# A change to a kernel

A Trainium2 kernel in Tile. Each change is traced through the code before it is run; then its result is given, and at the end why.

## The inputs

From the reference program:

~~~python
D_MODEL = 2048
BATCH = 1
SEQ = 1024
DEPTH = 1
CHUNK = 64
EPS = 1e-6
D_A = D_MODEL // 2
A_HEADS = 8
A_DK = D_A // A_HEADS
A_DV = D_A // A_HEADS
D_B = D_MODEL // 2
CONV_W = 3
N_BRANCH = 2
IN_SIZES = (D_A, D_A, D_A, D_A, D_B, D_B, D_B, D_B)
IN_COLS = sum(IN_SIZES)
kernel_name = "hgrn2_shortconv_gated_hybrid"
_drawn_inputs = setup_inputs
def setup_inputs(seed: int = 0) -> dict:
    key = jax.random.key(seed)
    ks = jax.random.split(key, 16)
    f32 = jnp.float32
    nrm = lambda k, shape, scale: (jax.random.normal(k, shape, f32) * scale)
    return {
        "x": nrm(ks[0], (BATCH, SEQ, D_MODEL), 1.0),
        "c": nrm(ks[1], (BATCH, D_MODEL), 1.0),
        "w_ada": nrm(ks[2], (DEPTH, D_MODEL, 3 * D_MODEL), D_MODEL ** -0.5),
        "b_ada": nrm(ks[3], (DEPTH, 3 * D_MODEL), 0.02),
        "g_pre": 1.0 + nrm(ks[4], (DEPTH, D_MODEL), 0.02),
        "w_in": nrm(ks[5], (DEPTH, D_MODEL, IN_COLS), D_MODEL ** -0.5),
        "lb_logits": nrm(ks[6], (DEPTH + 1, D_A), 0.1),
        "g_head_a": 1.0 + nrm(ks[7], (DEPTH, A_DV), 0.02),
        "conv_w": nrm(ks[8], (DEPTH, CONV_W, D_B), CONV_W ** -0.5),
        "conv_b": nrm(ks[9], (DEPTH, D_B), 0.02),
        "w_up_a": nrm(ks[10], (DEPTH, D_A, D_MODEL), D_A ** -0.5),
        "w_up_b": nrm(ks[11], (DEPTH, D_B, D_MODEL), D_B ** -0.5),
        "w_merge": nrm(ks[12], (DEPTH, D_MODEL, N_BRANCH * D_MODEL), D_MODEL ** -0.5),
        "b_merge": nrm(ks[13], (DEPTH, N_BRANCH * D_MODEL), 0.02),
        "w_o": nrm(ks[14], (DEPTH, D_MODEL, D_MODEL), D_MODEL ** -0.5),
        "g_post": 1.0 + nrm(ks[15], (DEPTH, D_MODEL), 0.02),
    }
def setup_inputs(seed=0):
    import zlib
    import numpy as np
    out = dict(_drawn_inputs(seed))
    spreads = {}
    factors = {'g_pre': 3.018,
     'lb_logits': 3.998,
     'g_head_a': 64.0,
     'conv_b': 37.842,
     'b_merge': 8.0,
     'g_post': 14.766}
    for name, (base, spread) in spreads.items():
        noise = np.random.default_rng([zlib.crc32(name.encode()), seed]).standard_normal(out[name].shape)
        drawn = base * np.exp(spread * noise) if base else spread * noise
        out[name] = __import__('jax').numpy.asarray(drawn.astype(out[name].dtype))
    for name, factor in factors.items():
        out[name] = (out[name] * factor).astype(out[name].dtype)
    return out
~~~

## The kernel

This version passes the check below.

~~~python
from contextlib import ExitStack
import concourse.bass as bass
import concourse.tile as tile
from concourse import mybir
from concourse.masks import make_identity
from concourse._compat import with_exitstack
F32 = mybir.dt.float32
F32R = mybir.dt.float32r
U8 = mybir.dt.uint8
AF = mybir.ActivationFunctionType
ALU = mybir.AluOpType
AX = mybir.AxisListType
P = 128
S = 1024
D = 2048
KT = D // P
HS = 512
NH = 8
CH = 64
EPS = 1e-6
@with_exitstack
def tile_hgrn2_shortconv_block(
    ctx: ExitStack,
    tc: tile.TileContext,
    x, c, w_ada, b_ada, g_pre, w_in, lb_logits, g_head_a, conv_w, conv_b,
    w_up_a, w_up_b, w_merge, b_merge, w_o, g_post, out,
):
    nc = tc.nc
    mult, add, sub = ALU.mult, ALU.add, ALU.subtract
    x = x[0]
    out = out[0]
    w_ada_v = w_ada[0].rearrange("(k p) (t e) -> p k t e", p=P, t=3)
    halves_v = lambda w: w[0].rearrange("(g two p) e -> p two g e", p=P, two=2)
    w_in_v, w_merge_v = halves_v(w_in), halves_v(w_merge)
    w_up_a_v, w_up_b_v = halves_v(w_up_a), halves_v(w_up_b)
    w_o_v = w_o[0].rearrange("(g two p) (q c e) -> p two g q c e", p=P, two=2, q=2, c=2)
    const = ctx.enter_context(tc.tile_pool(name="const", bufs=1))
    wp = ctx.enter_context(tc.tile_pool(name="wp", bufs=2))
    big = ctx.enter_context(tc.tile_pool(name="big", bufs=38, side="right"))
    dram = ctx.enter_context(tc.tile_pool(name="dram", bufs=1, space=bass.MemoryType.DRAM))
    psum = ctx.enter_context(tc.tile_pool(name="psum", bufs=4, space=bass.MemoryType.PSUM))
    NU = 48
    u_scr = [dram.tile([P, 3, HS], F32, name=f"u_scr{i}") for i in range(NU)]
    s_scr = [dram.tile([P, 2, S], F32, name=f"s_scr{i}") for i in range(NU)]
    hb_scr = [[dram.tile([P, S], F32, name=f"hb_scr{p}_{g}") for g in range(8)] for p in range(3)]
    y_scr = [dram.tile([P, S], F32, name=f"y_scr{i}") for i in range(16)]
    g_scr = [dram.tile([P, S], F32, name=f"g_scr{i}") for i in range(32)]
    pb_scr = [dram.tile([P, S], F32, name=f"pb_scr{i}") for i in range(16)]
    m_scr = [dram.tile([P, S], F32, name=f"m_scr{i}") for i in range(16)]
    t2_scr = [dram.tile([P, S], F32, name=f"t2_scr{i}") for i in range(8)]
    gg_scr = dram.tile([P, D], F32, name="gg_scr")
    def ps(tag, name):
        return psum.tile([P, HS], F32, tag=tag, name=name)
    def bigt(dt, name):
        return big.tile([P, S], dt, tag="big", name=name)
    def pair(name):
        return big.tile([P, 2, HS], F32R, tag="big", name=name)
    ident = const.tile([P, P], F32, name="ident")
    make_identity(nc, ident)
    rows_c = const.tile([16, P], F32, name="rows_c")
    nc.scalar.dma_start(out=rows_c, in_=c[0].rearrange("(n p) -> n p", p=P))
    rows_a = const.tile([80, P], F32, name="rows_a")
    rows_b = const.tile([49, P], F32, name="rows_b")
    b_rows = b_ada[0].rearrange("(n p) -> n p", p=P)
    nc.gpsimd.dma_start(out=rows_a[0:16], in_=g_pre[0].rearrange("(n p) -> n p", p=P))
    nc.gpsimd.dma_start(out=rows_a[16:48], in_=b_rows[0:32])
    nc.gpsimd.dma_start(out=rows_a[48:80], in_=b_merge[0].rearrange("(n p) -> n p", p=P))
    nc.gpsimd.dma_start(out=rows_b[0:24], in_=conv_w[0].rearrange("j (n p) -> (j n) p", p=P))
    nc.gpsimd.dma_start(out=rows_b[24:32], in_=conv_b[0].rearrange("(n p) -> n p", p=P))
    nc.gpsimd.dma_start(out=rows_b[32:48], in_=lb_logits.rearrange("r (n p) -> (r n) p", p=P))
    nc.gpsimd.dma_start(out=rows_b[48:49], in_=g_head_a)
    eps_t = const.tile([P, 1], F32, name="eps_t")
    nc.vector.memset(eps_t, EPS)
    ones = const.tile([P, P], F32, name="ones")
    nc.vector.memset(ones, 1.0)
    pc = ps("aux", "pc")
    nc.tensor.transpose(out=pc[:, 0:16], in_=rows_c, identity=ident[0:16, 0:16])
    c_act = const.tile([P, 16], F32, name="c_act")
    nc.scalar.activation(out=c_act, in_=pc[:, 0:16], func=AF.Exp, scale=-1.0)
    nc.vector.tensor_scalar(out=c_act, in0=c_act, scalar1=1.0, scalar2=None, op0=add)
    nc.vector.reciprocal(out=c_act, in_=c_act)
    nc.vector.tensor_mul(out=c_act, in0=pc[:, 0:16], in1=c_act)
    cols = const.tile([P, 80 + 49], F32, name="cols")
    nc.tensor.transpose(out=pc[:, 16:96], in_=rows_a, identity=ident[0:80, 0:80])
    nc.tensor.transpose(out=pc[:, 96:145], in_=rows_b, identity=ident[0:49, 0:49])
    nc.vector.tensor_copy(out=cols, in_=pc[:, 16:145])
    gpre_c = cols[:, 0:16]
    bshift_c = cols[:, 16:32]
    bscale_c = cols[:, 32:48]
    bm_c = cols[:, 48:80]
    cw_c = cols[:, 80:104]
    cb_c = cols[:, 104:112]
    gh_c = cols[:, 128:129]
    ones_r = const.tile([P, P], F32R, name="ones_r")
    nc.vector.tensor_copy(out=ones_r, in_=ones)
    ss = const.tile([P, 8, 2], F32, name="ss")
    rr = const.tile([P, 8], F32, name="rr")
    lo_h, hi_h = slice(0, HS), slice(HS, S)
    halves = [lo_h, hi_h]
    def mm3(o, ah, al, bh, bl, first, last):
        nc.tensor.matmul(o, ah, bh, start=first, stop=False, skip_group_check=True)
        nc.tensor.matmul(o, ah, bl, start=False, stop=False, skip_group_check=True)
        nc.tensor.matmul(o, al, bh, start=False, stop=last, skip_group_check=True)
    def split_w(raw, shape=(8, P), out_t=None):
        if out_t is None:
            out_t = [wp.tile([P, *shape], F32R, tag=t, name=t) for t in ("w_hi", "w_lo")]
        hi, lo = out_t
        nc.scalar.copy(out=hi, in_=raw)
        nc.vector.tensor_sub(out=lo, in0=raw, in1=hi.bitcast(F32))
        return hi, lo
    def split_h(t, raw, eng):
        eng(out=t[:, 0], in_=raw)
        nc.vector.tensor_sub(out=t[:, 1], in0=raw, in1=t[:, 0].bitcast(F32))
    STAGES = ("p1", "p6", "p2", "p7", "p5", "p4", "p3")
    def factor(stage, he, ho, tmp):
        b11, b12, b21, b22 = he[:, lo_h], he[:, hi_h], ho[:, lo_h], ho[:, hi_h]
        v = nc.vector
        if stage == "p1":
            return b11
        if stage == "p6":
            v.tensor_sub(out=b11, in0=b12, in1=b11)
            t = tmp()
            v.tensor_sub(out=t, in0=b22, in1=b11)
            v.tensor_sub(out=b12, in0=b22, in1=b12)
            return t
        if stage == "p2":
            return b21
        if stage == "p7":
            return b12
        if stage == "p5":
            return b11
        if stage == "p4":
            t = tmp()
            v.tensor_sub(out=t, in0=b22, in1=b11)
            v.tensor_sub(out=b21, in0=t, in1=b21)
            return b21
        return b22
    def product(o, w, f, more=False):
        n = len(f)
        for g in range(n):
            mm3(o, w[0][:, g], w[1][:, g], f[g][:, 0], f[g][:, 1], g == 0 and not more, g == n - 1)
    ph_pool = tc.tile_pool(name="ph0", bufs=2)
    ph = ph_pool.__enter__()
    xrow = [[None] * 2 for _ in range(8)]
    xT = [None] * KT
    def load_x(si):
        for q in range(2):
            t = bigt(F32, f"x_{si}_{q}")
            nc.sync.dma_start(out=t, in_=x[si * P:(si + 1) * P, q * S:(q + 1) * S])
            xrow[si][q] = t
    def norm_x(si):
        for q in range(2):
            xq = xrow[si][q]
            junk = wp.tile([P, S], F32, tag="raw", name="junk", bufs=5)
            if q:
                nc.scalar.activation(out=junk, in_=xq, func=AF.Square, accum_out=ss[:, si, q:q + 1])
            else:
                nc.vector.scalar_tensor_tensor(out=junk, in0=xq, scalar=1.0, in1=xq, op0=mult, op1=mult, accum_out=ss[:, si, q:q + 1])
        rs = rr[:, si:si + 1]
        nc.vector.tensor_add(out=rs, in0=ss[:, si, 0:1], in1=ss[:, si, 1:2])
        nc.scalar.activation(out=rs, in_=rs, func=AF.Sqrt, scale=1.0 / D, bias=eps_t)
        nc.vector.reciprocal(out=rs, in_=rs)
        if si % 2:
            nc.vector.tensor_scalar(out=xrow[si][1], in0=xrow[si][1], scalar1=rs, scalar2=None, op0=mult)
        else:
            nc.scalar.activation(out=xrow[si][1], in_=xrow[si][1], func=AF.Copy, scale=rs)
        nc.gpsimd.tensor_scalar(out=xrow[si][0], in0=xrow[si][0], scalar1=rs, scalar2=0.0, op0=mult, op1=add)
    def transpose_x(hf):
        for k in range(KT):
            p = ps("mm", "px")
            for st in range(4):
                nc.tensor.transpose(out=p[:, st * P:(st + 1) * P],
                                    in_=xrow[hf * 4 + st][k // 8][:, (k % 8) * P:(k % 8 + 1) * P], identity=ident)
            if hf == 0:
                xT[k] = bigt(F32, f"xT_{k}")
            if k % 2:
                nc.vector.tensor_copy(out=xT[k][:, halves[hf]], in_=p)
            else:
                nc.scalar.copy(out=xT[k][:, halves[hf]], in_=p)
    a_c = const.tile([P, 16], F32, name="a_c")
    sh_c = const.tile([P, 16], F32, name="sh_c")
    blocks = [(t, q) for q in range(4) for t in (1, 0)]
    on_vector = (1, 4)
    def ada_block(n):
        t, q = blocks[n]
        on_v = n in on_vector
        row = ph.tile([P, HS], F32, tag="row", name="row")
        if not on_v:
            prow = ps("aux", "prow")
        for k in range(0, KT, 2):
            raw = ph.tile([P, 2, HS], F32, tag="ada", name="ada_raw", bufs=4)
            nc.sync.dma_start(out=raw, in_=w_ada_v[:, k:k + 2, t, q * HS:(q + 1) * HS])
            for j in (k, k + 1):
                sc = c_act[:, j:j + 1]
                if not on_v:
                    nc.tensor.matmul(prow[0:1, :], sc, raw[:, j - k, :], start=(j == 0), stop=(j == KT - 1))
                elif j == 0:
                    nc.vector.tensor_scalar(out=row, in0=raw[:, 0, :], scalar1=sc, scalar2=None, op0=mult)
                else:
                    nc.vector.scalar_tensor_tensor(out=row, in0=raw[:, j - k, :], scalar=sc, in1=row, op0=mult, op1=add)
        if not on_v:
            nc.vector.tensor_copy(out=row[0:1, :], in_=prow[0:1, :])
        pa = ps("aux", "pa")
        for b in range(4):
            bs = slice(b * P, (b + 1) * P)
            n_p = P if on_v else 1
            nc.tensor.matmul(pa[:, b:b + 1], row[0:n_p, bs], ones[0:n_p, 0:1], start=(b == 0), stop=(b == 3), skip_group_check=True)
        k4 = slice(4 * q, 4 * q + 4)
        if t == 1:
            nc.vector.tensor_add(out=a_c[:, k4], in0=pa[:, 0:4], in1=bscale_c[:, k4])
            nc.vector.scalar_tensor_tensor(out=a_c[:, k4], in0=a_c[:, k4], scalar=1.0, in1=gpre_c[:, k4], op0=add, op1=mult)
        else:
            nc.vector.tensor_add(out=sh_c[:, k4], in0=pa[:, 0:4], in1=bshift_c[:, k4])
    fa = {s: [None] * 8 for s in STAGES}
    def factors_h(g):
        for k in (2 * g, 2 * g + 1):
            nc.scalar.activation(out=xT[k], in_=xT[k], func=AF.Identity, scale=a_c[:, k:k + 1], bias=sh_c[:, k:k + 1])
        tmp = lambda: ph.tile([P, HS], F32, tag="t", name="t2")
        for s in STAGES:
            raw = factor(s, xT[2 * g], xT[2 * g + 1], tmp)
            t = pair(f"f{s}_{g}")
            if s in ("p5", "p4", "p3"):
                split_h(t, raw, nc.gpsimd.tensor_copy)
                nc.gpsimd.dma_start(out=hb_scr[("p5", "p4", "p3").index(s)][g], in_=t.rearrange("p a b -> p (a b)").bitcast(F32))
            else:
                split_h(t, raw, nc.scalar.copy)
                fa[s][g] = t
    for si in range(8):
        load_x(si)
    for si in range(4):
        norm_x(si)
    transpose_x(0)
    ada_block(0)
    for si in range(4, 8):
        norm_x(si)
    transpose_x(1)
    ada_block(1)
    for q in range(4):
        if q:
            ada_block(2 * q)
            ada_block(2 * q + 1)
        factors_h(2 * q)
        factors_h(2 * q + 1)
    ph_pool.__exit__(None, None, None)
    ph_pool = tc.tile_pool(name="ph1", bufs=1, reuse_waits="tile")
    ph = ph_pool.__enter__()
    units = [(w_in_v, (2 * j) * 1024 + i * P, (2 * j + 1) * 1024 + i * P) for i in range(NH) for j in range(4)]
    units += [(w_merge_v, 256 * m, 256 * m + P) for m in range(16)]
    def load_q(view, par, e0):
        raw = wp.tile([P, 8, P], F32, tag="raw", name="w_raw", bufs=5)
        nc.sync.dma_start(out=raw, in_=view[:, par, :, e0:e0 + P])
        return raw
    def unit_a(u):
        view, e1, e2 = units[u]
        a11, a21 = load_q(view, 0, e1), load_q(view, 0, e2)
        a22, a12 = load_q(view, 1, e2), load_q(view, 1, e1)
        o = ph.tile([P, 3, HS], F32, tag="o", name="o", bufs=2)
        s1, s2, s4 = (ph.tile([P, 8, P], F32, tag=f"s{n}", name=f"s{n}") for n in (1, 2, 4))
        px, py = ps("mm", "px"), ps("mm", "py")
        product(px, split_w(a11), fa["p1"])
        nc.vector.tensor_add(out=s1, in0=a21, in1=a22)
        nc.vector.tensor_sub(out=s2, in0=s1, in1=a11)
        nc.gpsimd.dma_start(out=s_scr[u][:, 0], in_=s1.rearrange("p a b -> p (a b)"))
        nc.scalar.copy(out=o[:, 2], in_=px)
        product(py, split_w(s2), fa["p6"])
        nc.vector.tensor_add(out=o[:, 1], in0=o[:, 2], in1=py)
        nc.vector.tensor_sub(out=s4, in0=a12, in1=s2)
        nc.gpsimd.dma_start(out=s_scr[u][:, 1], in_=s4.rearrange("p a b -> p (a b)"))
        product(px, split_w(a12), fa["p2"], more=True)
        nc.scalar.copy(out=o[:, 0], in_=px)
        nc.vector.tensor_sub(out=a21, in0=a11, in1=a21)
        product(py, split_w(a21), fa["p7"], more=True)
        nc.vector.tensor_add(out=o[:, 2], in0=o[:, 2], in1=py)
        nc.gpsimd.dma_start(out=u_scr[u], in_=o)
    gacc = [None]
    def gate_step(n):
        eb, kq = n // 8, n % 8
        raw = bigt(F32, "ga_raw").rearrange("p (k e) -> p k e", k=2)
        nc.sync.dma_start(out=raw, in_=w_ada_v[:, 2 * kq:2 * kq + 2, 2, eb * HS:(eb + 1) * HS])
        if kq == 0:
            gacc[0] = bigt(F32, "gacc")
        acc = gacc[0][:, lo_h]
        for j in range(2):
            k = 2 * kq + j
            if k == 0:
                nc.vector.tensor_scalar(out=acc, in0=raw[:, 0, :], scalar1=c_act[:, 0:1], scalar2=None, op0=mult)
            else:
                nc.vector.scalar_tensor_tensor(out=acc, in0=raw[:, j, :], scalar=c_act[:, k:k + 1], in1=acc, op0=mult, op1=add)
        if kq == 7:
            pg = ps("aux", "pg")
            nc.tensor.matmul(pg, ones, acc, start=True, stop=True)
            bg = bigt(F32, "bg")
            e0 = eb * HS
            nc.gpsimd.dma_start(out=bg[:, lo_h], in_=b_ada[:, 2 * D + e0:2 * D + e0 + HS].to_broadcast([P, HS]))
            nc.gpsimd.dma_start(out=bg[:, hi_h], in_=g_post[:, e0:e0 + HS].to_broadcast([P, HS]))
            gg = gacc[0][:, hi_h]
            nc.vector.tensor_add(out=gg, in0=pg, in1=bg[:, lo_h])
            nc.vector.tensor_mul(out=gg, in0=gg, in1=bg[:, hi_h])
            nc.gpsimd.dma_start(out=gg_scr[:, e0:e0 + HS], in_=gg)
    for u in range(NU):
        unit_a(u)
        if u >= 4 and u < 36:
            gate_step(u - 4)
    ph_pool.__exit__(None, None, None)
    ph_pool = tc.tile_pool(name="ph2", bufs=1, reuse_waits="tile")
    ph = ph_pool.__enter__()
    fb = {s: [None] * 8 for s in ("p5", "p4", "p3")}
    for n, s in enumerate(("p5", "p4", "p3")):
        for g in range(8):
            fb[s][g] = pair(f"f{s}_{g}")
            nc.gpsimd.dma_start(out=fb[s][g].rearrange("p a b -> p (a b)").bitcast(F32), in_=hb_scr[n][g])
    d_ring = []
    d_n = [0]
    def d_tile():
        if len(d_ring) < 6:
            d_ring.append(bigt(F32, f"d{len(d_ring)}"))
        t = d_ring[d_n[0] % 6]
        d_n[0] += 1
        return t
    def unit_b(u):
        view, e1, e2 = units[u]
        s1, s4 = (wp.tile([P, 8, P], F32, tag="raw", name="s_raw", bufs=5) for _ in range(2))
        nc.sync.dma_start(out=s1.rearrange("p a b -> p (a b)"), in_=s_scr[u][:, 0])
        a22 = load_q(view, 1, e2)
        d1, d2 = d_tile(), d_tile()
        nc.sync.dma_start(out=d2[:, lo_h], in_=u_scr[u][:, 2])
        nc.sync.dma_start(out=s4.rearrange("p a b -> p (a b)"), in_=s_scr[u][:, 1])
        nc.sync.dma_start(out=d1.rearrange("p (a b) -> p a b", a=2), in_=u_scr[u][:, 0:2])
        pz, pw = ps("mm", "pz"), ps("mm", "pw")
        product(pz, split_w(s1), fb["p5"])
        nc.vector.tensor_add(out=d2[:, hi_h], in0=d2[:, lo_h], in1=pz)
        product(pw, split_w(a22), fb["p4"])
        nc.vector.tensor_sub(out=d2[:, lo_h], in0=d2[:, lo_h], in1=pw)
        product(pz, split_w(s4), fb["p3"], more=True)
        nc.vector.tensor_add(out=d1[:, hi_h], in0=d1[:, hi_h], in1=pz)
        return d1, d2
    scan_m = ph.tile([P, HS], F32, name="scan_m")
    nc.vector.memset(scan_m, 1.0)
    nc.vector.memset(scan_m.rearrange("p (c t) -> p c t", t=CH)[:, :, 0:1], 0.0)
    cmask_f = ph.tile([P, P], F32, name="cmask_f")
    nc.gpsimd.memset(cmask_f, 1.0)
    nc.gpsimd.affine_select(
        out=cmask_f, in_=cmask_f, pattern=[[1, P]], compare_op=ALU.is_ge,
        fill=0.0, base=0, channel_multiplier=-1,
    )
    cmask = ph.tile([P, 4, P], U8, name="cmask")
    for j in range(4):
        nc.vector.tensor_copy(out=cmask[:, j, :], in_=cmask_f)
    sc_buf = [ph.tile([P, 4, P], F32, name=f"sc_buf{i}") for i in range(2)]
    for t in sc_buf:
        nc.gpsimd.memset(t, 0.0)
    lbt = const.tile([P, 6, 8], F32, name="lbt")
    noml = const.tile([P, 8], F32, name="noml")
    lb_c, oml_c = lbt[:, 4, :], lbt[:, 5, :]
    l0, l1 = cols[:, 112:120], cols[:, 120:128]
    nc.vector.tensor_max(lbt[:, 0, :], l0, l1)
    nc.vector.tensor_sub(lbt[:, 1, :], l0, lbt[:, 0, :])
    nc.vector.tensor_sub(lbt[:, 2, :], l1, lbt[:, 0, :])
    nc.scalar.activation(out=lbt[:, 1:3, :], in_=lbt[:, 1:3, :], func=AF.Exp)
    nc.vector.tensor_add(lbt[:, 3, :], lbt[:, 1, :], lbt[:, 2, :])
    nc.vector.reciprocal(out=lbt[:, 3, :], in_=lbt[:, 3, :])
    nc.vector.tensor_mul(lbt[:, 4, :], lbt[:, 1, :], lbt[:, 3, :])
    nc.vector.tensor_scalar(out=lbt[:, 5, :], in0=lbt[:, 4, :], scalar1=-1.0, scalar2=1.0, op0=mult, op1=add)
    nc.vector.tensor_scalar(out=noml, in0=lbt[:, 5, :], scalar1=-1.0, scalar2=None, op0=mult)
    slots = {}
    def wide(tag):
        if tag not in slots:
            slots[tag] = bigt(F32, tag)
        return slots[tag]
    def small(name, dt=F32):
        return ph.tile([P, HS], dt, tag="m", name=name, bufs=5)
    class Head:
        def __init__(self, hd):
            self.hd = hd
        def f(self, sig):
            hd = self.hd
            nc.scalar.activation(out=sig, in_=sig, func=AF.Sigmoid)
            lf, b, e1, e2, e3 = wide("lf"), wide("b"), wide("e1"), wide("e2"), wide("e3")
            dec = ph.tile([P, S // CH, 1], F32, tag="dec", name="dec")
            nc.scalar.activation(out=lf, in_=sig, func=AF.Ln, scale=oml_c[:, hd:hd + 1], bias=lb_c[:, hd:hd + 1])
            nc.vector.tensor_scalar(out=sig, in0=sig, scalar1=noml[:, hd:hd + 1], scalar2=oml_c[:, hd:hd + 1], op0=mult, op1=add)
            for hs in halves:
                nc.vector.tensor_tensor_scan(out=b[:, hs], data0=scan_m, data1=lf[:, hs], initial=0.0, op0=mult, op1=add)
            b3, e23, e33 = (t.rearrange("p (c t) -> p c t", t=CH) for t in (b, e2, e3))
            nch = S // CH
            nc.vector.tensor_sub(out=e33, in0=b3[:, :, CH - 1:CH].to_broadcast([P, nch, CH]), in1=b3)
            nc.vector.tensor_sub(out=e23, in0=b3, in1=b3[:, :, CH // 2 - 1:CH // 2].to_broadcast([P, nch, CH]))
            nc.scalar.activation(out=e3, in_=e3, func=AF.Exp)
            nc.scalar.activation(out=e1, in_=e2, func=AF.Exp)
            nc.scalar.activation(out=e2, in_=e2, func=AF.Exp, scale=-1.0)
            nc.scalar.activation(out=b, in_=b, func=AF.Exp)
            nc.vector.tensor_mul(out=e3, in0=e3, in1=sig)
            nc.vector.tensor_mul(out=e2, in0=e2, in1=sig)
            nc.gpsimd.tensor_copy(out=dec, in_=b3[:, :, CH - 1:CH])
            d2 = dec.rearrange("p (b two) x -> p b two x", two=2)
            decp = ph.tile([P, S // P, 1], F32, tag="decp", name="decp")
            nc.gpsimd.tensor_mul(out=decp, in0=d2[:, :, 0], in1=d2[:, :, 1])
            self.e1, self.e2, self.e3, self.eb, self.dec, self.decp = e1, e2, e3, b, d2, decp
        def q(self, src):
            for t in (self.e1, self.eb):
                nc.vector.tensor_mul(out=t, in0=t, in1=src)
        def flip(self, dst, src):
            for hf in range(2):
                p = ps("aux", "pk")
                for j in range(4):
                    nc.tensor.transpose(out=p[:, j * P:(j + 1) * P], in_=src[:, hf * HS + j * P:hf * HS + (j + 1) * P], identity=ident)
                nc.scalar.copy(out=dst[:, halves[hf]], in_=p)
        def k_nat(self):
            self.flip(self.e3, self.e3)
        def v(self, src):
            self.vn = wide("vn")
            self.flip(self.vn, src)
        def z(self, src):
            self.zs = wide("zs")
            nc.scalar.activation(out=self.zs, in_=src, func=AF.Sigmoid)
            nc.vector.tensor_mul(out=self.zs, in0=self.zs, in1=src)
        def scores(self):
            px = [ps("aux", "sc0"), ps("aux", "sc1")]
            for blk in range(8):
                hf, c0 = blk // 4, (blk % 4) * P
                t0, t1 = slice(blk * P, blk * P + CH), slice(blk * P + CH, blk * P + P)
                lo, up = px[hf][0:CH], px[1 - hf][CH:P]
                first, last = blk % 4 == 0, blk % 4 == 3
                nc.tensor.matmul(lo[:, c0:c0 + CH], self.e2[:, t0], self.e1[:, t0], start=first, stop=False, skip_group_check=True)
                nc.tensor.matmul(up[:, c0 + CH:c0 + P], self.e2[:, t1], self.e1[:, t1], start=first, stop=last, skip_group_check=True)
                nc.tensor.matmul(lo[:, c0 + CH:c0 + P], self.e3[:, t0], self.eb[:, t1], start=False, stop=last, skip_group_check=True)
            for hf in range(2):
                nc.vector.copy_predicated(out=sc_buf[hf][0:CH].rearrange("p a b -> p (a b)"),
                                          mask=cmask[0:CH].rearrange("p a b -> p (a b)"), data=px[hf][0:CH])
                nc.vector.copy_predicated(out=sc_buf[hf][CH:P, :, CH:P], mask=cmask[CH:P, :, CH:P],
                                          data=px[1 - hf][CH:P].rearrange("p (a b) -> p a b", b=P)[:, :, CH:P])
            k4, q4 = (t.rearrange("p (b two t) -> p b two t", two=2, t=CH) for t in (self.e3, self.eb))
            nc.vector.tensor_mul(out=k4[:, :, 0], in0=k4[:, :, 0], in1=self.dec[:, :, 1].to_broadcast([P, 8, CH]))
            nc.vector.tensor_mul(out=q4[:, :, 1], in0=q4[:, :, 1], in1=self.dec[:, :, 0].to_broadcast([P, 8, CH]))
        def states(self):
            st = ph.tile([P, 7, P], F32, tag="st", name="st")
            pd = [ps("aux", "pd0"), ps("aux", "pd1")]
            for b in range(7):
                bs = slice(b * P, (b + 1) * P)
                nc.tensor.matmul(pd[b // 4][:, (b % 4) * P:(b % 4 + 1) * P], self.e3[:, bs], self.vn[:, bs],
                                 start=(b % 4 == 0), stop=(b in (3, 6)), skip_group_check=True)
            for b in range(7):
                dsc = pd[b // 4][:, (b % 4) * P:(b % 4 + 1) * P]
                if b == 0:
                    nc.vector.tensor_copy(out=st[:, 0, :], in_=dsc)
                else:
                    nc.vector.scalar_tensor_tensor(out=st[:, b, :], in0=st[:, b - 1, :], scalar=self.decp[:, b, :], in1=dsc, op0=mult, op1=add)
            self.st = st
        def o(self):
            self.po = [ps("aux", "po0"), ps("aux", "po1")]
            self.sq = []
            for hf in range(2):
                po = self.po[hf]
                for j in range(4):
                    b = hf * 4 + j
                    nc.tensor.matmul(po[:, j * P:(j + 1) * P], self.vn[:, b * P:(b + 1) * P], sc_buf[hf][:, j, :],
                                     start=(j == 0), stop=False, skip_group_check=True)
                for j in range(4):
                    b = hf * 4 + j
                    if b > 0:
                        nc.tensor.matmul(po[:, j * P:(j + 1) * P], self.st[:, b - 1, :], self.eb[:, b * P:(b + 1) * P],
                                         start=False, stop=(j == 3), skip_group_check=True)
                sq = small("sq")
                nc.scalar.activation(out=sq, in_=po, func=AF.Square)
                hi, lo = small("sqh", F32R), small("sql", F32R)
                nc.gpsimd.tensor_copy(out=hi, in_=sq)
                nc.vector.tensor_sub(out=lo, in0=sq, in1=hi.bitcast(F32))
                self.sq.append((hi, lo))
        def norm(self):
            rs = []
            for hf in range(2):
                pss = ps("aux", "pss")
                nc.tensor.matmul(pss, ones_r, self.sq[hf][0], start=True, stop=False)
                nc.tensor.matmul(pss, ones_r, self.sq[hf][1], start=False, stop=True)
                r = small("r")
                nc.scalar.activation(out=r, in_=pss, func=AF.Ln, scale=1.0 / P, bias=eps_t)
                rs.append(r)
            for hf in range(2):
                r, zs = rs[hf], self.zs[:, halves[hf]]
                nc.scalar.activation(out=r, in_=r, func=AF.Exp, scale=-0.5)
                nc.vector.scalar_tensor_tensor(out=r, in0=self.po[hf], scalar=gh_c, in1=r, op0=mult, op1=mult)
                nc.vector.tensor_mul(out=zs, in0=zs, in1=r)
            nc.gpsimd.dma_start(out=y_scr[self.hd], in_=self.zs)
    def conv(ct, d_bb, d_cc, d_vb, d_zb):
        u = ph.tile([P, S + 2], F32, tag="u", name="u")
        nc.gpsimd.memset(u[:, 0:2], 0.0)
        nc.vector.tensor_mul(out=u[:, 2:S + 2], in0=d_cc, in1=d_vb)
        y = wide("y")
        nc.vector.tensor_scalar(out=y, in0=u[:, 0:S], scalar1=cw_c[:, ct:ct + 1], scalar2=cb_c[:, ct:ct + 1], op0=mult, op1=add)
        for j in (1, 2):
            nc.vector.scalar_tensor_tensor(out=y, in0=u[:, j:j + S], scalar=cw_c[:, j * 8 + ct:j * 8 + ct + 1], in1=y, op0=mult, op1=add)
        nc.vector.tensor_mul(out=y, in0=y, in1=d_bb)
        nc.vector.tensor_mul(out=y, in0=y, in1=d_zb)
        nc.scalar.activation(out=d_zb, in_=d_zb, func=AF.Sigmoid)
        nc.vector.tensor_mul(out=y, in0=y, in1=d_zb)
        nc.gpsimd.dma_start(out=y_scr[8 + ct], in_=y)
    for i in range(NH):
        hd = Head(i)
        d_q, d_f = unit_b(4 * i)
        hd.f(d_f)
        hd.q(d_q)
        d_v, d_z = unit_b(4 * i + 1)
        hd.v(d_v)
        hd.z(d_z)
        hd.scores()
        d_bb, d_cc = unit_b(4 * i + 2)
        hd.k_nat()
        hd.states()
        d_vb, d_zb = unit_b(4 * i + 3)
        hd.o()
        conv(i, d_bb, d_cc, d_vb, d_zb)
        hd.norm()
    for m in range(16):
        for j, t in enumerate(unit_b(32 + m)):
            et = 2 * m + j
            nc.scalar.activation(out=t, in_=t, func=AF.Sigmoid, bias=bm_c[:, et:et + 1])
            nc.gpsimd.dma_start(out=g_scr[et], in_=t)
    ph_pool.__exit__(None, None, None)
    ph_pool = tc.tile_pool(name="ph3", bufs=1, reuse_waits="tile")
    ph = ph_pool.__enter__()
    def up(view, y0, g0, finish):
        ys = []
        for i in range(8):
            t = bigt(F32, f"y{i}")
            nc.sync.dma_start(out=t, in_=y_scr[y0 + i])
            ys.append(t)
        tmp = lambda: ph.tile([P, HS], F32, tag="t", name="t2", bufs=2)
        fy = {}
        for s in STAGES:
            fy[s] = []
            for g in range(4):
                raw = factor(s, ys[2 * g], ys[2 * g + 1], tmp)
                t = pair(f"y{s}_{g}")
                split_h(t, raw, nc.scalar.copy)
                fy[s].append(t)
        for du in range(8):
            raws = []
            for par in range(2):
                raw = wp.tile([P, 4, 2, P], F32, tag="raw", name="w_raw", bufs=5)
                nc.sync.dma_start(out=raw.rearrange("p g c e -> p g (c e)"), in_=view[:, par, :, du * 256:(du + 1) * 256])
                raws.append(raw)
            a11, a21 = raws[0][:, :, 0], raws[0][:, :, 1]
            a12, a22 = raws[1][:, :, 0], raws[1][:, :, 1]
            gs = []
            for j in range(2):
                t = bigt(F32, "g")
                nc.gpsimd.dma_start(out=t, in_=g_scr[g0 + 2 * du + j])
                gs.append(t)
            s1, s2, s3, s4 = (ph.tile([P, 4, P], F32, tag=f"s{n}", name=f"s{n}") for n in (1, 2, 3, 4))
            two = [[wp.tile([P, 2, 4, P], F32R, tag=t, name=t) for t in ("w_hi", "w_lo")] for _ in range(4)]
            n_two = [0]
            def sp(raw):
                n = n_two[0]
                n_two[0] += 1
                return split_w(raw, out_t=[t[:, n % 2] for t in two[n // 2]])
            px, py, pz, pw = ps("mm", "px"), ps("mm", "py"), ps("mm", "pz"), ps("mm", "pw")
            o2 = ph.tile([P, S], F32, tag="o2", name="o2")
            ut = ph.tile([P, HS], F32, tag="ut", name="ut")
            v = nc.vector
            product(px, sp(a11), fy["p1"])
            v.tensor_add(out=s1, in0=a21, in1=a22)
            v.tensor_sub(out=s2, in0=s1, in1=a11)
            nc.scalar.copy(out=o2[:, lo_h], in_=px)
            product(py, sp(s2), fy["p6"])
            v.tensor_sub(out=s3, in0=a11, in1=a21)
            v.tensor_sub(out=s4, in0=a12, in1=s2)
            v.tensor_add(out=ut, in0=o2[:, lo_h], in1=py)
            product(px, sp(a12), fy["p2"], more=True)
            v.tensor_mul(out=gs[0][:, lo_h], in0=gs[0][:, lo_h], in1=px)
            product(py, sp(s3), fy["p7"], more=True)
            v.tensor_add(out=o2[:, lo_h], in0=o2[:, lo_h], in1=py)
            product(pz, sp(s1), fy["p5"])
            v.tensor_add(out=o2[:, hi_h], in0=o2[:, lo_h], in1=pz)
            product(pw, sp(a22), fy["p4"])
            v.tensor_sub(out=o2[:, lo_h], in0=o2[:, lo_h], in1=pw)
            v.tensor_mul(out=gs[1], in0=gs[1], in1=o2)
            product(pz, sp(s4), fy["p3"], more=True)
            v.tensor_add(out=ut, in0=ut, in1=pz)
            v.tensor_mul(out=gs[0][:, hi_h], in0=gs[0][:, hi_h], in1=ut)
            finish(du, gs)
    def keep_b(du, gs):
        for j in range(2):
            nc.gpsimd.dma_start(out=pb_scr[2 * du + j], in_=gs[j])
    def merge(du, gs):
        for j in (1, 0):
            t = bigt(F32, "pb")
            nc.sync.dma_start(out=t, in_=pb_scr[2 * du + j])
            nc.vector.tensor_add(out=gs[j], in0=gs[j], in1=t)
            nc.gpsimd.dma_start(out=m_scr[2 * du + j], in_=gs[j])
    up(w_up_b_v, 8, 16, keep_b)
    up(w_up_a_v, 0, 0, merge)
    ph_pool.__exit__(None, None, None)
    ph_pool = tc.tile_pool(name="ph4", bufs=1, reuse_waits="tile")
    ph = ph_pool.__enter__()
    gg = ph.tile([P, D], F32, name="gg")
    nc.gpsimd.dma_start(out=gg, in_=gg_scr)
    ms = []
    for k in range(KT):
        t = bigt(F32, f"m{k}")
        nc.sync.dma_start(out=t, in_=m_scr[k])
        ms.append(t)
    sso = const.tile([P, 8, 4], F32, name="sso")
    ro = const.tile([P, 8], F32, name="ro")
    og = [[None] * 2 for _ in range(8)]
    def out_tile(si, cp):
        if og[si][cp] is None:
            og[si][cp] = big.tile([P, 2, HS], F32, tag="big", name=f"og{si}_{cp}")
        return og[si][cp]
    n_w = [0]
    def block(par, g, c):
        n_w[0] += 1
        raw = wp.tile([P, 2, HS], F32, tag="raw", name="w_raw", bufs=5)
        nc.sync.dma_start(out=raw, in_=w_o_v[:, par, g, :, c, :])
        return raw
    def left(s, g):
        me, mo = ms[2 * g], ms[2 * g + 1]
        a11, a21, a12, a22 = me[:, lo_h], me[:, hi_h], mo[:, lo_h], mo[:, hi_h]
        v = nc.vector
        if s in ("p1", "p2", "p4", "p3"):
            return {"p1": a11, "p2": a12, "p4": a22, "p3": a12}[s]
        t = ph.tile([P, HS], F32, tag="t", name="t2", bufs=2)
        if s == "p7":
            v.tensor_sub(out=t, in0=a11, in1=a21)
            return t
        v.tensor_add(out=t, in0=a21, in1=a22)
        if s == "p6":
            v.tensor_sub(out=t, in0=t, in1=a11)
            v.tensor_sub(out=a12, in0=a12, in1=t)
        return t
    def right(s, g):
        v = nc.vector
        if s in ("p1", "p2", "p3"):
            return block(*{"p1": (0, g, 0), "p2": (1, g, 0), "p3": (1, g, 1)}[s])
        if s in ("p6", "p7"):
            b22, b12 = block(1, g, 1), block(0, g, 1)
            v.tensor_sub(out=b22, in0=b22, in1=b12)
            if s == "p6":
                b11 = block(0, g, 0)
                v.tensor_add(out=b22, in0=b22, in1=b11)
                nc.gpsimd.dma_start(out=t2_scr[g], in_=b22.rearrange("p a b -> p (a b)"))
            return b22
        if s == "p5":
            b12, b11 = block(0, g, 1), block(0, g, 0)
            v.tensor_sub(out=b12, in0=b12, in1=b11)
            return b12
        t2 = wp.tile([P, 2, HS], F32, tag="raw", name="t2", bufs=5)
        nc.sync.dma_start(out=t2.rearrange("p a b -> p (a b)"), in_=t2_scr[g])
        b21 = block(1, g, 0)
        v.tensor_sub(out=t2, in0=t2, in1=b21)
        return t2
    def square(si, cp, cc):
        junk = ph.tile([P, HS], F32, tag="t", name="junk", bufs=2)
        n = 2 * cp + cc
        nc.scalar.activation(out=junk, in_=og[si][cp][:, cc], func=AF.Square, accum_out=sso[:, si, n:n + 1])
    def finish(si):
        rs = ro[:, si:si + 1]
        nc.vector.tensor_reduce(out=rs, in_=sso[:, si, :], axis=AX.X, op=add)
        nc.scalar.activation(out=rs, in_=rs, func=AF.Sqrt, scale=1.0 / D, bias=eps_t)
        nc.vector.reciprocal(out=rs, in_=rs)
        for cp in range(2):
            xr = bigt(F32, "xr")
            nc.gpsimd.dma_start(out=xr, in_=x[si * P:(si + 1) * P, cp * S:(cp + 1) * S])
            o = og[si][cp].rearrange("p a b -> p (a b)")
            nc.vector.scalar_tensor_tensor(out=xr, in0=o, scalar=rs, in1=xr, op0=mult, op1=add)
            (nc.sync, nc.scalar)[cp].dma_start(out=out[si * P:(si + 1) * P, cp * S:(cp + 1) * S], in_=xr)
    def gain(si, cp, cc):
        t = og[si][cp][:, cc]
        nc.vector.tensor_mul(out=t, in0=t, in1=gg[:, (2 * cp + cc) * HS:(2 * cp + cc + 1) * HS])
    for s in ("p1", "p2", "p6", "p7", "p5", "p4", "p3"):
        po = [ps(("aux", "mm")[n // 4], f"po{n}") for n in range(8)]
        for g in range(8):
            lt = ph.tile([P, 2, HS], F32R, tag="lt", name="lt", bufs=3)
            split_h(lt, left(s, g), nc.scalar.copy)
            wh, wl = split_w(right(s, g), shape=(2, HS))
            for t in range(4):
                ts = slice(t * P, (t + 1) * P)
                for cp in range(2):
                    mm3(po[2 * t + cp], lt[:, 0, ts], lt[:, 1, ts], wh[:, cp], wl[:, cp], g == 0, g == 7)
        for t in range(4):
            for cp in range(2):
                p, v = po[2 * t + cp], nc.vector
                o1, o2 = out_tile(t, cp), out_tile(4 + t, cp)
                if s == "p1":
                    nc.scalar.copy(out=o1[:, 1], in_=p)
                elif s == "p2":
                    v.tensor_add(out=o1[:, 0], in0=o1[:, 1], in1=p)
                    square(t, cp, 0)
                    gain(t, cp, 0)
                elif s == "p6":
                    v.tensor_add(out=o1[:, 1], in0=o1[:, 1], in1=p)
                elif s == "p7":
                    v.tensor_add(out=o2[:, 0], in0=o1[:, 1], in1=p)
                elif s == "p5":
                    v.tensor_add(out=o2[:, 1], in0=o2[:, 0], in1=p)
                    square(4 + t, cp, 1)
                    v.tensor_add(out=o1[:, 1], in0=o1[:, 1], in1=p)
                    gain(4 + t, cp, 1)
                elif s == "p4":
                    v.tensor_sub(out=o2[:, 0], in0=o2[:, 0], in1=p)
                    square(4 + t, cp, 0)
                    gain(4 + t, cp, 0)
                else:
                    v.tensor_add(out=o1[:, 1], in0=o1[:, 1], in1=p)
                    square(t, cp, 1)
                    gain(t, cp, 1)
            if s == "p4":
                finish(4 + t)
            elif s == "p3":
                finish(t)
    ph_pool.__exit__(None, None, None)
_INS = ['x', 'c', 'w_ada', 'b_ada', 'g_pre', 'w_in', 'lb_logits', 'g_head_a', 'conv_w', 'conv_b',
        'w_up_a', 'w_up_b', 'w_merge', 'b_merge', 'w_o', 'g_post']
_OUTS = [((1, 1024, 2048), 'float32')]
def kernel(**inputs):
    import numpy as _np
    import concourse.bacc as _bacc
    import concourse.tile as _tile
    from concourse import mybir as _mybir
    from concourse.bass_utils import run_bass_kernel_spmd as _run
    nc = _bacc.Bacc("TRN2", target_bir_lowering=False, num_devices=1, dynamic_dma_scratch_size=2048)
    arrays, args = {}, []
    for name in _INS:
        a = _np.ascontiguousarray(inputs[name])
        arrays[f"in_{name}_dram"] = a
        args.append(nc.dram_tensor(f"in_{name}_dram", a.shape, _mybir.dt.from_np(a.dtype), kind="ExternalInput").ap())
    for i, (shape, dtype) in enumerate(_OUTS):
        dt = _mybir.dt.from_np(_np.dtype(dtype))
        args.append(nc.dram_tensor(f"out_{i}_dram", shape, dt, kind="ExternalOutput").ap())
    with _tile.TileContext(nc, schedule_with_timeline_sim=True) as tc:
        tile_hgrn2_shortconv_block(tc, *args)
    r = _run(nc, [arrays], core_ids=[0])
    got = tuple(r.results[0][f"out_{i}_dram"] for i in range(len(_OUTS)))
    return got[0]
~~~

## The check

Each version is built for the chip and then run in the instruction-level simulator with its race detector on. The run must end, and the outputs must be finite and agree with the reference within bounds. A version can fail by a data race, a semaphore race, a deadlock, NaN or inf, wrong values, a read of memory that it has not written, or a refusal by the build. The simulator fills memory that was never written with NaN and refuses most reads of bytes that still belong to an earlier tile. Tile gives a tile its slot at its first write; tiles of one tag take their slots in the order in which the code first writes them, while other ready work may be reordered; a deadlock over slots is found when the kernel is built.

## Change 1, to the kernel above

~~~diff
--- before.py
+++ after.py
@@ -36,7 +36,7 @@
     w_o_v = w_o[0].rearrange("(g two p) (q c e) -> p two g q c e", p=P, two=2, q=2, c=2)
     const = ctx.enter_context(tc.tile_pool(name="const", bufs=1))
     wp = ctx.enter_context(tc.tile_pool(name="wp", bufs=2))
-    big = ctx.enter_context(tc.tile_pool(name="big", bufs=38, side="right"))
+    big = ctx.enter_context(tc.tile_pool(name="big", bufs=37, side="right"))
     dram = ctx.enter_context(tc.tile_pool(name="dram", bufs=1, space=bass.MemoryType.DRAM))
     psum = ctx.enter_context(tc.tile_pool(name="psum", bufs=4, space=bass.MemoryType.PSUM))
     NU = 48
@@ -151,7 +151,7 @@
     def norm_x(si):
         for q in range(2):
             xq = xrow[si][q]
-            junk = wp.tile([P, S], F32, tag="raw", name="junk", bufs=5)
+            junk = wp.tile([P, S], F32, tag="raw", name="junk", bufs=7)
             if q:
                 nc.scalar.activation(out=junk, in_=xq, func=AF.Square, accum_out=ss[:, si, q:q + 1])
             else:
@@ -246,31 +246,47 @@
     ph = ph_pool.__enter__()
     units = [(w_in_v, (2 * j) * 1024 + i * P, (2 * j + 1) * 1024 + i * P) for i in range(NH) for j in range(4)]
     units += [(w_merge_v, 256 * m, 256 * m + P) for m in range(16)]
-    def load_q(view, par, e0):
-        raw = wp.tile([P, 8, P], F32, tag="raw", name="w_raw", bufs=5)
+    def load_q(view, par, e0, bufs=7):
+        raw = wp.tile([P, 8, P], F32, tag="raw", name="w_raw", bufs=bufs)
         nc.sync.dma_start(out=raw, in_=view[:, par, :, e0:e0 + P])
         return raw
+    n_hi = [0]
+    def split_in(raw):
+        n_hi[0] += 1
+        hi = wp.tile([P, 8, P], F32R, tag=("w_hi", "w_lo")[n_hi[0] % 2], name="hi")
+        nc.scalar.copy(out=hi, in_=raw)
+        lo = raw.bitcast(F32R)
+        nc.vector.tensor_sub(out=lo, in0=raw, in1=hi.bitcast(F32))
+        return hi, lo
+    def product2(oa, wa, fa_, ob, wb, fb_):
+        for g in range(8):
+            for i, j in ((0, 0), (0, 1), (1, 0)):
+                for o, w, f in ((oa, wa, fa_), (ob, wb, fb_)):
+                    nc.tensor.matmul(o, w[i][:, g], f[g][:, j], start=(g == 0 and i + j == 0), stop=(g == 7 and i == 1),
+                                     skip_group_check=True)
     def unit_a(u):
         view, e1, e2 = units[u]
         a11, a21 = load_q(view, 0, e1), load_q(view, 0, e2)
         a22, a12 = load_q(view, 1, e2), load_q(view, 1, e1)
         o = ph.tile([P, 3, HS], F32, tag="o", name="o", bufs=2)
-        s1, s2, s4 = (ph.tile([P, 8, P], F32, tag=f"s{n}", name=f"s{n}") for n in (1, 2, 4))
-        px, py = ps("mm", "px"), ps("mm", "py")
-        product(px, split_w(a11), fa["p1"])
-        nc.vector.tensor_add(out=s1, in0=a21, in1=a22)
-        nc.vector.tensor_sub(out=s2, in0=s1, in1=a11)
-        nc.gpsimd.dma_start(out=s_scr[u][:, 0], in_=s1.rearrange("p a b -> p (a b)"))
+        s2, s4 = (ph.tile([P, 8, P], F32, tag="s", name=f"s{n}", bufs=3) for n in (2, 4))
+        px, py, pz, pw = ps("mm", "px"), ps("mm", "py"), ps("aux", "pz"), ps("aux", "pw")
+        v = nc.vector
+        v.tensor_add(out=a22, in0=a21, in1=a22)
+        nc.gpsimd.dma_start(out=s_scr[u][:, 0], in_=a22.rearrange("p a b -> p (a b)"))
+        v.tensor_sub(out=s2, in0=a22, in1=a11)
+        v.tensor_sub(out=a21, in0=a11, in1=a21)
+        w1 = split_in(a11)
+        v.tensor_sub(out=s4, in0=a12, in1=s2)
+        nc.gpsimd.dma_start(out=s_scr[u][:, 1], in_=s4.rearrange("p a b -> p (a b)"))
+        w6 = split_in(s2)
+        product2(px, w1, fa["p1"], py, w6, fa["p6"])
+        w2, w7 = split_in(a12), split_in(a21)
         nc.scalar.copy(out=o[:, 2], in_=px)
-        product(py, split_w(s2), fa["p6"])
-        nc.vector.tensor_add(out=o[:, 1], in0=o[:, 2], in1=py)
-        nc.vector.tensor_sub(out=s4, in0=a12, in1=s2)
-        nc.gpsimd.dma_start(out=s_scr[u][:, 1], in_=s4.rearrange("p a b -> p (a b)"))
-        product(px, split_w(a12), fa["p2"], more=True)
-        nc.scalar.copy(out=o[:, 0], in_=px)
-        nc.vector.tensor_sub(out=a21, in0=a11, in1=a21)
-        product(py, split_w(a21), fa["p7"], more=True)
-        nc.vector.tensor_add(out=o[:, 2], in0=o[:, 2], in1=py)
+        v.tensor_add(out=o[:, 1], in0=o[:, 2], in1=py)
+        product2(pz, w2, fa["p2"], pw, w7, fa["p7"])
+        v.tensor_add(out=o[:, 0], in0=o[:, 2], in1=pz)
+        v.tensor_add(out=o[:, 2], in0=o[:, 1], in1=pw)
         nc.gpsimd.dma_start(out=u_scr[u], in_=o)
     gacc = [None]
     def gate_step(n):
@@ -319,7 +335,7 @@
         return t
     def unit_b(u):
         view, e1, e2 = units[u]
-        s1, s4 = (wp.tile([P, 8, P], F32, tag="raw", name="s_raw", bufs=5) for _ in range(2))
+        s1, s4 = (wp.tile([P, 8, P], F32, tag="raw", name="s_raw", bufs=7) for _ in range(2))
         nc.sync.dma_start(out=s1.rearrange("p a b -> p (a b)"), in_=s_scr[u][:, 0])
         a22 = load_q(view, 1, e2)
         d1, d2 = d_tile(), d_tile()
@@ -536,7 +552,7 @@
         for du in range(8):
             raws = []
             for par in range(2):
-                raw = wp.tile([P, 4, 2, P], F32, tag="raw", name="w_raw", bufs=5)
+                raw = wp.tile([P, 4, 2, P], F32, tag="raw", name="w_raw", bufs=7)
                 nc.sync.dma_start(out=raw.rearrange("p g c e -> p g (c e)"), in_=view[:, par, :, du * 256:(du + 1) * 256])
                 raws.append(raw)
             a11, a21 = raws[0][:, :, 0], raws[0][:, :, 1]
@@ -609,7 +625,7 @@
     n_w = [0]
     def block(par, g, c):
         n_w[0] += 1
-        raw = wp.tile([P, 2, HS], F32, tag="raw", name="w_raw", bufs=5)
+        raw = wp.tile([P, 2, HS], F32, tag="raw", name="w_raw", bufs=7)
         nc.sync.dma_start(out=raw, in_=w_o_v[:, par, g, :, c, :])
         return raw
     def left(s, g):
@@ -643,7 +659,7 @@
             b12, b11 = block(0, g, 1), block(0, g, 0)
             v.tensor_sub(out=b12, in0=b12, in1=b11)
             return b12
-        t2 = wp.tile([P, 2, HS], F32, tag="raw", name="t2", bufs=5)
+        t2 = wp.tile([P, 2, HS], F32, tag="raw", name="t2", bufs=7)
         nc.sync.dma_start(out=t2.rearrange("p a b -> p (a b)"), in_=t2_scr[g])
         b21 = block(1, g, 0)
         v.tensor_sub(out=t2, in0=t2, in1=b21)
~~~

### Trace

1. The diff, hunk by hunk.
 - Pool `big`: `bufs` 38 to 37, tag "big", 4096 bytes per slot.
 - `junk` in `norm_x`: tag "raw", 5 to 7.
 - `load_q`: parameter `bufs=7`, tag "raw". New `split_in` uses tags "w_hi"/"w_lo" and writes the low part over `raw`. New `product2` interleaves two accumulation groups.
 - `unit_a`: `s1` goes into `a22`; `s2` and `s4` use tag "s" with 3 slots in `ph1`; `pz` and `pw` come from "aux"; the sums into `o` are rearranged.
 - `unit_b`, `up`, `block` and `t2` in `right`: tag "raw", 5 to 7.

2. Bytes per partition, because the total is tight.
 - `const`: six 512-byte tiles (3072), `cols` 516 rounded to 544, small tiles 704: 4320.
 - `wp`: "w_hi" and "w_lo" 4 × 4096 = 16384, "raw" 7 × 4096 = 28672: 45056.
 - `big`: 37 × 4096 = 151552.
 - `ph2`: `scan_m` 2048, `cmask_f` 512, `cmask` 512, `sc_buf` 4096, `dec` 64, `decp` 32, "m" 10240, `st` 3584, `u` 4128: 25216.
 - Sum: 226144. The Trainium skill's SBUF page gives 224 KiB active, 229376. With the kernel's `dynamic_dma_scratch_size=2048` taken off, about 227,200 remain, so about 1,000 are spare.
 - `ph1` holds `o` 12288 and "s" 12288, 24576 in all, and `ph4` holds 8192 + 4096 + 12288 = 24576. Both are below `ph2`. Space closes.

3. Does 37 suffice in `ph0`? `load_x` takes 16 slots and `xT` 16, which is 32. In `factors_h(7)` two `xT` tiles are live with 4 × 8 = 32 kept factors, and each spilled pair adds one. That is 35 for the first, and earlier spills free after their DMA. Three slots are left for spilled pairs. It fits.

4. Does 37 suffice in `ph1`? `fa` holds 32. `gate_step` needs `gacc`, `ga_raw` and, at `kq == 7`, `bg`. Five slots remain for these three, and each `ga_raw` is released after its two vector reads. It fits.

5. In-place low part in `unit_a`. Does any read of a raw value come after `split_in` overwrote it?
 - `a11` is read by `s2` and by the new `a21` before `w1 = split_in(a11)`.
 - `s2` is read by `s4 = a12 - s2` before `split_in(s2)`.
 - `a12` is read by `s4` before `split_in(a12)`; `a21` has no later raw reader.
 - `a22` goes out by DMA as s1 and is not split.
 Inside `split_in`, `hi` is copied from `raw` before the subtraction writes `raw`. The subtraction has the same start and unit stride for `in0` and output, with two SBUF inputs; the VectorE page gives `tensor_tensor` no 2-port mode, so the reordering hazard of that mode does not arise. `lo` is produced under the F32R dtype. The values are sound.

6. Slots of the split tiles. `n_hi` runs 1, 2, 3, 4 in one unit: "w_lo", "w_hi", "w_lo", "w_hi". Two of each exist, so four high parts fit. Unit u+1's first waits for the matmuls of `w1`, which depend on nothing later. "raw" needs four per unit out of seven. "s" needs two out of three, and unit 1's `s4` waits for unit 0's `s2` or `s4` to be released. No cycle.

7. PSUM. `px`, `py` are two of four "mm" banks; `pz`, `pw` and `pg` are in "aux". Each interleaved group owns a bank, so the `first_mm` clear of one, which the PSUM page puts at a bank by the written quadrants, cannot touch the other. `start` is true only at g = 0, i = j = 0; `stop` at g = 7, i = 1.

8. Arithmetic. Before: o0 = p1 + p2, o1 = p1 + p6, o2 = p1 + p6 + p7. Now `o[:, 2]` = p1, `o[:, 1]` = p1 + p6, `o[:, 0]` = `o[:, 2]` + p2, then `o[:, 2]` = `o[:, 1]` + p7. The p1 copy is read for o0 before it is replaced. Equal.

9. Does 37 suffice in `ph2`? Count of "big" tiles:
 - `fb[s][g] = pair(...)`: 3 × 8 = 24, read by every `unit_b` through u = 47.
 - `if len(d_ring) < 6`: 6 tiles, reused until u = 47.
 - `wide` keeps each tile in `slots`: "lf", "b", "e1", "e2", "e3", "vn", "zs" from `Head`, and "y" from `conv`: 8.
 Total 24 + 6 + 8 = 38, against 37 slots. The old pool held exactly this many.

10. Could one be released before "y" is first written? In head 0, units 0 to 2 fill `d0` to `d5`, `hd.f` takes five wide tiles, `hd.v` and `hd.z` two: 24 + 6 + 7 = 37, the whole pool. `conv(0)` then writes `y`, the 38th. The earliest final uses among the others are in head 7: "lf" is last read by the scan in `Head(7).f`, fed by unit 28. The `fb` tiles and the ring last longer.

11. Could reordering carry head 7 past the blocked `conv(0)`? Ring indices: unit 3 writes `d0`, `d1`; unit 4 writes `d2`, `d3`; unit 5 writes `d4`, `d5`. Unit 2 left `d_bb` in `d4`, and `conv(0)` reads it in `tensor_mul(out=y, in0=y, in1=d_bb)`, after the first write of `y`. Unit 5 must wait for that read, head 1 waits for unit 5, and later heads reuse `e1`, `vn` and the ring behind it. So `y` waits for the release of "lf" or another tile, that release waits for head 7, and head 7 waits for `conv(0)`. The loop closes on every schedule.

12. Later phases, briefly. `up` holds 8 `ys` and 28 factor pairs, but `factor` runs stage by stage and the `ys` die only after "p3". At its last pairs that is up to 28 + 8 = 36, and `g` tiles come after `ys` are freed. It fits 37. In `ph4`, 16 `ms` and 16 `og` with `xr` fit.

13. Weighing. The rewritten `unit_a` holds up in values, banks and slots. The one-slot cut of `big` meets a demand of 38 simultaneously live tiles in `ph2`, with nothing released until after the blocked write. That is certain on every order, and a slot cycle is found when the kernel is built. The forecast is a deadlock over "big" slots at the first write of `y`.

Verdict before the run: it deadlocks (chance of passing: 4 in 100).

### Result

The version deadlocked.

~~~text
DeadlockException: Deadlock detected!
Tile u_8964 (needed by I-8965, InstMemset from kernel.py::502) is waiting for a slot of tag 'u' (without tag= or offset=, a tile's tag is its name) of pool 'ph2' (bufs=1); all of that tag's slots are held by u_8424.
Tile y_8427 (needed by I-8428, InstTensorScalarPtr from kernel.py::505) is waiting for a slot of tag 'big' of pool 'big' (bufs=37); all of that tag's slots are held by b_8001, d0_7905, d1_7906, d2_8028, d3_8029, d4_8175, d5_8176, e1_8002, e2_8003, e3_8004, fp3_0_7858, fp3_1_7860, fp3_2_7862, fp3_3_7864, fp3_4_7866, fp3_5_7868, fp3_6_7870, fp3_7_7872, fp4_0_7842, fp4_1_7844, fp4_2_7846, fp4_3_7848, fp4_4_7850, fp4_5_7852, fp4_6_7854, fp4_7_7856, fp5_0_7826, fp5_1_7828, fp5_2_7830, fp5_3_7832, fp5_4_7834, fp5_5_7836, fp5_6_7838, fp5_7_7840, lf_8000, vn_8122, zs_8135.
Tile w_hi_8906 (needed by I-8908, InstTensorCopy from kernel.py::108) is waiting for a slot of tag 'w_hi' (without tag= or offset=, a tile's tag is its name) of pool 'wp' (bufs=2); all of that tag's slots are held by w_hi_8780, w_hi_8877.
Tile pw_8847 (needed by I-8881, InstMatmult from kernel.py::101) is waiting for a slot of tag 'mm' of pool 'psum' (bufs=4); all of that tag's slots are held by pw_8721, pz_8577, pz_8720, pz_8846.
Tile s_raw_9251 (needed by I-9253, InstDMACopy from kernel.py::339) is waiting for a slot of tag 'raw' of pool 'wp' (bufs=7); all of that tag's slots are held by s_raw_8839, s_raw_8992, s_raw_8993, s_raw_9108, s_raw_9109, w_raw_8995, w_raw_9111.
If the tiles on a line above must be live at the same time, raise bufs= for their tag or give some of them another tag.
  line 745, in kernel: with _tile.TileContext(nc, schedule_with_timeline_sim=True) as tc:
~~~

## Trying a fix

Steps 9 to 11 found it: `y_8427` finds all 37 "big" slots held by 24 `fp*` factors, `d0` to `d5` and seven wide tiles. A repair must cut the demand to 37, since a 38th slot overflows SBUF; `lf` is dead after `f`, so `y` can use it.

~~~diff
--- before.py
+++ after.py
@@ -502,5 +502,5 @@
         nc.gpsimd.memset(u[:, 0:2], 0.0)
         nc.vector.tensor_mul(out=u[:, 2:S + 2], in0=d_cc, in1=d_vb)
-        y = wide("y")
+        y = wide("lf")
         nc.vector.tensor_scalar(out=y, in0=u[:, 0:S], scalar1=cw_c[:, ct:ct + 1], scalar2=cb_c[:, ct:ct + 1], op0=mult, op1=add)
         for j in (1, 2):
~~~

The demand in `ph2` becomes 24 + 6 + 7 = 37, equal to `bufs=37`, and no space is added. `conv(i)` writes the tile after the scans of `Head(i)` have read it; the next head's Ln write waits for the DMA to `y_scr`. Both follow code order, so no new cycle arises. The other phases peak at 36 or less. What remains is a second fault that the deadlock hid, such as the in-place F32R low part in `split_in`. Chance of passing: 90 in 100.

The patched version was refused by the build.

~~~text
DOES NOT COMPILE: [INTERNAL_ERROR] [NCC_INLA001] Unhandled exception with message: === BIR verification failed ===
Reason: Instruction output is consumed by FP32r matmult I-1257 but is not rounded to FP32r
Instruction: I-1227
Opcode: DMACopy
Instruction Source: (DMACopy: I-1227)Source Kernel "kernel:"File "kernel.py",line 251
Output index: 0
Argument AP:
Access Pattern: [[1024,128],[128,8],[1,128]]
Offset: 0
Memory Location: {w_raw_1226}@SB<0,10592>(128x4096)#Internal DebugInfo: <w_raw_1226||[128, 8, 128]>
[cut]
~~~

### A second try, on top of the first

The first fault is gone: no slot deadlock is reported, and a fault that it hid now shows. The build refuses `w_raw_1226`, because the DMACopy I-1227 of line 251 in `load_q` fills it unrounded and the FP32r matmul I-1257 consumes the same location. Change 1 brings this about with `lo = raw.bitcast(F32R)`: the subtraction rounds its output, but the tile keeps its unrounded first writer. `a11`, `a12`, `a21` and `s2` all pass through that line, so step 5's acceptance of the low part falls for all four. `lo` needs an F32R tile of its own, as in `split_w`. With the tag that `hi` does not take, `w1` and `w6` together use two "w_hi" and two "w_lo" slots, exactly the four there are, so no space is added. The message is cut after its `Memory Location` line.

~~~diff
--- before.py
+++ after.py
@@ -256,5 +256,5 @@
         hi = wp.tile([P, 8, P], F32R, tag=("w_hi", "w_lo")[n_hi[0] % 2], name="hi")
         nc.scalar.copy(out=hi, in_=raw)
-        lo = raw.bitcast(F32R)
+        lo = wp.tile([P, 8, P], F32R, tag=("w_lo", "w_hi")[n_hi[0] % 2], name="lo")
         nc.vector.tensor_sub(out=lo, in0=raw, in1=hi.bitcast(F32))
         return hi, lo
~~~

Every stationary operand of `product2` now lies in a tile written only as F32R, the form that `split_w` passes with. The four tiles of `w1` and `w6` fill both tags; those of `w2` and `w7` wait for the first `product2`, which depends on nothing after it, so no cycle arises. The byte total stays the same. The remaining risk is a fault in values or ordering, since the simulator has not yet run this version. Chance of passing: 91 in 100.

The patched version passed the check.

The run confirms that both patches together pass the check; the patched version was not run on a chip. The separate F32R tile for `lo` cures the refusal. The first try says that a repair must cut the demand to 37. That holds only with "raw" kept at seven slots: a sixth in place of the seventh would free 4096 bytes, which with the roughly 1,000 spare leaves room for a 38th "big" slot. No run tested that. The second patch gives up the low part written in place and an overlap: the splits for `w2` and `w7` must wait for tiles of `w1` and `w6`, which the first `product2` reads. The deeper "raw" ring and the interleaved groups stay.

## Why change 1 failed

The first rule comes from the deadlock message: a tile waits until some slot of its tag is free. Before the change, `bufs=38` gave "y" a slot beside the tiles that `slots`, `d_ring` and `fb` keep from head to head.

The second rule comes from the build's refusal: the output of an instruction that an FP32r matmul consumes has to be rounded to FP32r, and the build counted the load that first filled the tile although a rounded subtraction wrote over it. Before the change `split_w` put both parts into F32R tiles of their own, so no load of unrounded weights shared a tile with an FP32r matmul operand. The `fb` tiles are filled by a DMA through `.bitcast(F32)` and feed FP32r matmuls too, and they pass. They are declared F32R and their bytes were rounded before they went to `hb_scr`; the printed message does not show what the build goes by here.

On a chip. The build stops while the instructions are being ordered, so no program exists and nothing reaches a chip.

The trace in hindsight. Steps 9, 10 and 11 hold and decide the deadlock. Step 12 is false in a detail, without effect on the finding: it says "the `ys` die only after "p3"" and counts "28 + 8 = 36". The four even `ys` are last read at "p4", through `b11`, and "p3" reads only `b22` of the odd ones. The least demand there is 29: 24 pairs + 4 odd tiles + 1 new pair at the start of "p3". The byte total of step 2 recounts to 226144.

Step 5 asked only whether the values survive the write in place. It did not ask what else had written the tile that the matmul reads, and the build refused that tile once the deadlock was gone. The patched version passed with the low part in a tile of its own, so the in-place `lo` never ran to an output.

To carry over. When a pool's `bufs` is lowered, count per phase the tiles kept in lists, rings and dictionaries under that tag, including one first written late in the first loop trip, and check whether any can be released before that write. When an FP32r matmul operand is written in place over unrounded F32 data, check every writer of its tile, not only the last.
